# A change to a kernel

A Trainium2 kernel in raw Bass. Each change is traced through the code before it is run; then its result is given, and at the end why.

## The inputs

From the reference program:

~~~python
D_MODEL = 1024
BATCH = 1
SEQ = 512
DEPTH = 1
DEC_BATCH = 8
DEC_SEQ = 4
PAST_LEN = 512
PAGE_SIZE = 128
MIX_WIDTH = D_MODEL
HG_HEADS = 4
HG_DIM = (MIX_WIDTH // 2) // HG_HEADS
HG_WIDTH = HG_HEADS * HG_DIM
HG_CHUNK = 32
MB_HEADS = 8
MB_DIM = (MIX_WIDTH - HG_WIDTH) // MB_HEADS
MB_WIDTH = MB_HEADS * MB_DIM
MB_BLOCK = 256
MB_TOPK = 3
MB_QBLK = 64
IN_WIDTHS = (HG_WIDTH, HG_WIDTH, HG_WIDTH, HG_WIDTH, MB_WIDTH, MB_WIDTH, MB_WIDTH)
IN_PROJ = sum(IN_WIDTHS)
MEM_LEN = 256
XA_HEADS = 4
XA_DIM = D_MODEL // XA_HEADS
N_GROUPS = 4
EXP_PER_GROUP = 8
N_EXPERTS = N_GROUPS * EXP_PER_GROUP
EXP_TOPK = 2
D_EXPERT = D_MODEL
MOE_BLK = 128
RMS_EPS = 1e-6
kernel_name = 'hymba_hgrn2_moba_hmoe_step'
~~~

The reference program's inputs, by name, type and shape:

~~~text
x_prompt: float32 [1, 512, 1024]
x_sample: float32 [8, 4, 1024]
state_hgrn: float32 [1, 8, 4, 128, 128]
cache_moba_k: float32 [1, 40, 128, 8, 64]
cache_moba_v: float32 [1, 40, 128, 8, 64]
cache_mem_k: float32 [1, 8, 256, 4, 256]
cache_mem_v: float32 [1, 8, 256, 4, 256]
page_table: int32 [8, 4]
mem_prompt: float32 [1, 256, 1024]
g_mix: float32 [1, 1024]
w_in: float32 [1, 1024, 3584]
hg_lb: float32 [2, 512]
hg_norm: float32 [1, 128]
w_out: float32 [1, 1024, 1024]
g_cross: float32 [1, 1024]
g_mem: float32 [1, 1024]
w_xq: float32 [1, 1024, 1024]
w_xk: float32 [1, 1024, 1024]
w_xv: float32 [1, 1024, 1024]
w_xo: float32 [1, 1024, 1024]
g_ffn: float32 [1, 1024]
w_grp: float32 [1, 1024, 4]
b_grp: float32 [1, 4]
w_exp: float32 [1, 1024, 32]
b_exp: float32 [1, 32]
w1: float32 [1, 32, 1024, 1024]
w3: float32 [1, 32, 1024, 1024]
w2: float32 [1, 32, 1024, 1024]
g_final: float32 [1024]
~~~

## The kernel

This version passes the check below. Parts that the changes do not touch are left out, as marked.

~~~python
from contextlib import ExitStack
import numpy as np
import concourse.bass as bass
from concourse import mybir
F32 = mybir.dt.float32
U32 = mybir.dt.uint32
I32 = mybir.dt.int32
ACT = mybir.ActivationFunctionType
ALU = mybir.AluOpType
AX = mybir.AxisListType.X
P = 128
D = 1024
KC = D // P
SEQ = 512
NT = SEQ // P
NB, NQ = 8, 4
NS = NB * NQ
TOK = SEQ + NS
TILES = [(i, P) for i in range(NT)] + [(NT, NS)]
HG, HD = 4, 128
# ... lines 21 to 28 left out
NE = NG * EPG
# ... lines 30 to 60 left out
    sb = np.full((P, PAST + 2 * NS), NEG)
# ... lines 62 to 90 left out
def plan_jobs():
# ... lines 92 to 147 left out
    def keys_turned(what, b, engines="AVAV"):
# ... lines 149 to 202 left out
    for h in range(XH + 1):
# ... lines 204 to 206 left out
        if h:
            for k in range(MT):
                add("V", "XPT", h - 1, k)
            for c in range(2):
                add("A", "XOT", h - 1, c)
# ... lines 212 to 225 left out
    first_half("x2", [("XOsT", 1, 0), ("XOsT", 1, 1)])
    add("V", "x2", 1, LAST_HALF[0])
    for n, i in enumerate(LAST_HALF):
# ... lines 229 to 232 left out
        if n < NT:
            add("V", "x2", 1, LAST_HALF[n + 1])
# ... lines 235 to 250 left out
    def bank(self, *name):
        return self.psum[BANKS[self.number[name] % RING]]
    def wait_filled(self, eng, *name):
        eng.wait_ge(self.filled, self.number[name] + 1)
# ... lines 255 to 267 left out
        self.sem, self.n = sem, 0
# ... lines 269 to 274 left out
def step_kernel(nc, a):
    with ExitStack() as ctx:
        def sb(name, shape, dt=F32):
            return ctx.enter_context(nc.sbuf_tensor(name, shape, dt))
        def sem(name):
            return ctx.enter_context(nc.semaphore(name))
        ring = sb("ring", [P, 12, 2, D])
        r_x = sb("r_x", [P, 5 * D])
# ... lines 283 to 296 stand in the diff
        iota = sb("iota", [P, P])
        tokid = sb("tokid", [P, 5])
        steps = sb("steps", [P, 8])
# ... lines 300 to 307 left out
        hy0 = sb("hy0", [P, 5, HG])
        hnt = nt[:, :, 0:5 * HG].rearrange("p k (i h) -> p k i h", h=HG)
# ... lines 310 to 318 stand in the diff
        gates = sb("gates", [P, 2, 5])
        psum_t = ctx.enter_context(nc.psum_tensor("psum", [P, 8, 512], F32))
        psum = [psum_t[:, n, :] for n in range(8)]
        tok_rows = nc.dram_tensor("tok_rows", [TOK, D], F32, kind="Internal").ap()
        out_rows = nc.dram_tensor("out_rows", [NBLK * CAP, D], F32, kind="Internal").ap()
        def part(buf, at, *shape):
            n = int(np.prod(shape))
            v = buf[:, at:at + n]
            if len(shape) == 1:
                return v
            names = "abcd"[:len(shape)]
            kw = {c: s for c, s in zip(names[1:], shape[1:])}
            return v.rearrange(f"p ({' '.join(names)}) -> p {' '.join(names)}", **kw)
        alibi = part(early, 0, 2 * SEQ - P)
        sbias = part(early, 896, PAST + 2 * NS)
# ... lines 334 to 337 left out
        wslot = [part(flat, W0 + 4096 * n, KC, 512) for n in range(2)]
        xr = part(r_x, 0, 5, D)
        hT = part(r_h, 0, KC, TOK)
        mixT = part(r_mix, 0, KC, TOK)
        hn = [part(r_c, D * n, D) for n in range(2)]
        qh = part(r_c, 0, HG, TOK)
        fk = part(r_c, 4 * TOK, HG, TOK)
        mqT = part(r_c, 8 * TOK, 4, TOK)
        mkT = part(r_c, 12 * TOK, 4, TOK)
# ... lines 347 to 358 left out
            hgt[name] = part(flat, at, n)
            at += n
# ... lines 361 to 367 stand in the diff
        osq = part(r_mix, 0, 512)
        s0 = part(r_x, 0, NB, HG, HD)
        vhx = [part(r_c, (12 + n) * TOK, 4, HD) for n in range(2)]
        qx = part(r_mix, 512, HG, NB * NS)
# ... lines 372 to 375 left out
        kbuf = [part(r_h, 0, NPG, 512), part(r_c, 8 * TOK, NPG, 512), part(flat, TAIL + 4096, NPG, 512)]
# ... lines 377 to 379 left out
        sx = part(r_c, 0, PAST + NS)
        ptS = part(r_c, TOK, NPG, P)
        ptn = part(r_c, TOK + 512, P)
        osb = part(r_c, TOK + 512 + P, 512)
        qxm = part(flat, TAIL + 7168, 4, NB, 32)
        memx = part(flat, KV + 6144, MT, D)
        memT = part(r_h, 4 * TOK, KC, MEM)
        memk = [part(r_mix, 512, MT, 512), part(flat, KV + 5120, MT, 512)]
        memv = part(r_c, 4 * TOK, MT, D)
# ... lines 389 to 395 stand in the diff
        xvbuf = [part(flat, KV + 2048 * n, MT, D) for n in range(4)]
        xkT = [part(r_h, 2048 * n, KC, MEM) for n in range(2)]
# ... lines 398 to 400 left out
        qxx = part(flat, TAIL + 6144, KC, NB, 32)
# ... lines 402 to 410 left out
        for name, n in (("wr", KC * 40), ("bias", 40), ("lg", 40), ("m8", 8), ("gi", 1), ("ohg", NG), ("pr", NE),
# ... lines 412 to 424 left out
        i8 = sb("i8", [P, 2, 8], U32)
        lg, mt = rt["lg"], rt["mt"].rearrange("p (n k e) -> p n k e", n=5, k=2)
        ms, cs = (rt[name].rearrange("p (n e) -> p n e", n=5) for name in ("ms", "cs"))
# ... lines 428 to 438 stand in the diff
        J = Banks(nc, psum, sem)
        x_in = [sem(f"x{i}_in") for i in range(5)]
        gain0_in, gain_in = sem("gain0_in"), sem("gain_in")
        const_in = sem("const_in")
        ident_in = sem("ident_in")
        w_in = [sem(f"wslot{n}_in") for n in range(2)]
# ... lines 445 to 447 left out
        k_in = [sem(f"k{n}_in") for n in range(3)]
        v_in = sem("v_in")
        xk_in = [sem(f"xk{n}_in") for n in range(3)]
        xv_in = sem("xv_in")
        xr_in = [sem(f"xr{n}_in") for n in range(2)]
        rtw_in = sem("router_weights_in")
        rooted = sem("rooted")
        normed = sem("normed")
# ... lines 456 to 462 left out
        qx_done = sem("qx_done")
        sc_full, sc_free = sem("sample_scores_full"), sem("sample_scores_free")
# ... lines 465 to 470 stand in the diff
        ov_placed, ov_tabled, ov_routed = sem("overflow_placed"), sem("overflow_tabled"), sem("overflow_routed")
        stored_ids = sem("store_indices")
        out_mk, out_mv, out_s, out_memv = (sem(f"out_{n}") for n in ("mk", "mv", "s", "memv"))
# ... lines 474 to 478 left out
        wm_in = [sem(f"moe_w{r}_in") for r in range(6)]
        wm_odd_in = [sem(f"moe_odd_w{r}_in") for r in range(2)]
        wm_last_in = [sem(f"moe_last_down_w{q}_in") for q in range(2)]
        up_used, down_used = sem("moe_up_weights_used"), sem("moe_down_weights_used")
# ... lines 483 to 488 left out
        rows_in = [sem(f"out_rows{n}_in") for n in range(2)]
        late_in = [sem(f"late_rows{n}_in") for n in range(2)]
        moe_done, late_stored = sem("moe_done"), sem("late_stored")
        yg_in = [sem(f"yg{n}_in") for n in range(5)]
        fin_out = sem("fin_out")
        block = ctx.enter_context(nc.Block())
        CONSTS = [(ident, "c_ident"), (maskd, "c_maskd"), (masko, "c_masko"), (masks, "c_masks"),
# ... lines 496 to 503 left out
        def rows(i):
            return P if i < NT else NS
        def tok(i):
            return slice(P * i, P * i + rows(i))
        last = {"hf": ("hf", 4), "hq": ("hq", 4), "mk": ("mk", 4), "mq": ("mq", 4), "mv": ("mv", 4),
                "hi": ("hi", 4), "hg": ("hg", 4)}
        for n in range(2):
# ... lines 511 to 514 left out
            last[f"xo{n}"] = ("x2", n, (NT, LAST_HALF[-1])[n])
        w_moe = [a["w1"][0], a["w3"][0], a["w2"][0]]
        def moe_place(r, u):
# ... lines 518 to 523 stand in the diff
            return not isinstance(j, int) or 2 * j + c >= 2
        def moe_chunk(r, e):
            m, q = (r % 2, r // 2) if r < 4 else (2, r - 4)
            return w_moe[m][e][512 * q:512 * (q + 1), :].rearrange("(p a) n -> p a n", a=4)
# ... lines 528 to 532 left out
        def _(sp):
            for i in range(NT):
                sp.dma_start(xr[:, i, :], x_rows[:, i, :]).then_inc(x_in[i], 16)
                if i == 0:
                    sp.dma_start(gain[:, :], a["g_mix"].to_broadcast([P, D])).then_inc(gain0_in, 16)
            sp.dma_start(xr[0:NS, NT, :], x_samp).then_inc(x_in[NT], 16)
            def weights(tag):
# ... lines 540 to 544 left out
                if tag == "mk":
                    sp.dma_start(wslot[n % 2][:, 0:KC // 2, :], src[:, 0:KC // 2, :]).then_inc(w_first_in, 16)
                    sp.dma_start(wslot[n % 2][:, KC // 2:, :], src[:, KC // 2:, :]).then_inc(w_in[n % 2], 16)
# ... lines 548 to 570 left out
            sp.wait_ge(out_mv, 32)
# ... lines 572 to 593 left out
            J.wait_filled(sp, "XS", XH - 1, 1)
            mem_values(range(3, 4))
            J.wait_filled(sp, "XOs", 0, 1)
# ... lines 597 to 609 stand in the diff
            def first_weights(b, n, u, expert):
                for r in range(2):
                    sp.wait_ge(up_used, 4 * b + (4 * n + r - 7))
                    sp.dma_start(moe_place(r, u), moe_chunk(r, expert)).then_inc(moe_in(r, u), 16)
            def up_weights(b, n, expert):
                for r in range(2, 4):
                    sp.wait_ge(up_used, 4 * b + (4 * n + r - 3))
                    sp.dma_start(moe_place(r, 0), moe_chunk(r, expert)).then_inc(wm_in[r], 16)
            def down_weights(b, n, expert, parts=(4, 5)):
                for place, r in enumerate(parts):
                    if max(parts[:place + 1]) == r:
# ... lines 621 to 627 stand in the diff
                    up_weights(e, n + 1, e + (n + 1))
                    down_weights(e, n, e + n, (5, 4) if n else (4, 5))
            first_weights(0, NE - 1, 1, NE - 1)
            up_weights(0, NE - 2, NE - 2)
            down_weights(0, NE - 3, NE - 3)
            up_weights(0, NE - 1, NE - 1)
            down_weights(0, NE - 2, NE - 2)
            for q in range(2):
                sp.wait_ge(up_used, 4 * (NE - 2) + q + 1)
                sp.dma_start(moe_place(q, 0), moe_chunk(4 + q, NE - 1)).then_inc(wm_last_in[q], 16)
            sp.wait_ge(ov_routed, 1)
            n_ov = sp.value_load(ovi[0:1, 0:1], min_val=0, max_val=XBLK)
            with sp.If(n_ov > 0):
                sp.wait_ge(down_used, 2 * NE)
                with sp.Fori(0, XBLK // 2) as j:
                    with sp.If(2 * j < n_ov):
                        for u in range(2):
                            ex = sp.value_load(ovi[0:1, bass.ds(2 * j + (u + 1), 1)], min_val=0, max_val=NE - 1)
                            first_weights(2 * j, NE + u, u, ex)
                            up_weights(2 * j, NE + u, ex)
                            down_weights(2 * j, NE + u, ex)
            for i, r in TILES:
                sp.wait_ge(normed, 13 + i)
# ... lines 651 to 653 left out
        def _(pool):
# ... lines 655 to 662 left out
            pool.dma_start(ghn[:, :], a["hg_norm"].to_broadcast([P, HD])).then_inc(const_in, 16)
            pool.memset(zeros[:, :], 0.0).then_inc(p_step, 1)
            pool.wait_ge(p_step, 1)
            n = XBLK * CAP * D // P // P
            pool.dma_start(out_rows[NE * CAP:, :].rearrange("(p r) (c d) -> p (r c) d", p=P, d=P),
                           zeros[:, :].unsqueeze(1).to_broadcast([P, n, P])).then_inc(zeros_out, 16)
            pool.wait_ge(normed, 5)
            pool.memset(part(r_x, 0, 2048), 0.0).then_inc(zeroed, 1)
            pool.memset(part(flat, KV + 7 * TOK + 3 * P, 3 * SEQ), 0.0).then_inc(zeroed, 1)
            pool.memset(atts[:, :], 0.0).then_inc(zeroed, 1)
            for k in range(NE // XBLK):
                pool.dma_start(out_rows[XBLK * CAP * k:XBLK * CAP * (k + 1), :].rearrange("(p r) (c d) -> p (r c) d", p=P, d=P),
                               zeros[:, :].unsqueeze(1).to_broadcast([P, n, P])).then_inc(zeros_out, 16)
            pool.dma_start(gain[:, :], a["g_mem"].to_broadcast([P, D])).then_inc(gain_in, 16)
# ... lines 677 to 680 left out
            pool.wait_ge(normed, 7)
            pool.dma_start(gain[:, :], a["g_cross"].to_broadcast([P, D])).then_inc(gain_in, 16)
# ... lines 683 to 690 left out
            pool.dma_start(xr[0:NS, NT, :], x_samp).then_inc(xr_in[1], 16)
# ... lines 692 to 694 left out
            pool.dma_start(rt["bias"][:, 0:NG], a["b_grp"].to_broadcast([P, NG])).then_inc(rtw_in, 16)
            pool.dma_start(rt["bias"][:, 8:40], a["b_exp"].to_broadcast([P, NE])).then_inc(rtw_in, 16)
            pool.dma_start(store, a["c_store"]).then_inc(rtw_in, 16)
            pool.dma_start(gcol[:, 0, :], a["g_ffn"].rearrange("o (k p) -> p (o k)", p=P),
                           allow_slow_non_contiguous=True).then_inc(rtw_in, 16)
            pool.dma_start(gcol[:, 1, :].rearrange("p (q m) -> p q m", q=2),
# ... lines 701 to 709 stand in the diff
                    .then_inc(xk_in[b % 3], 16)
            pool.wait_ge(routed, 1)
            pool.wait_ge(rows_out[0], 48)
# ... lines 713 to 719 left out
            def store_rows(e):
# ... lines 721 to 724 left out
                pool.indirect_dma_start(half_rows, bass.IndirectOffsetOnAxis(ap=sidx[:, e:e + 1], axis=0), ys[e % 2], None,
                                        bounds_check=2 * NE * CAP - 1, oob_is_err=False).then_inc(rows_in[e % 2], 16)
            gather(0)
            gather(1)
# ... lines 729 to 734 stand in the diff
            for c in range(NE // 2, NBLK // 2):
                with pool.If(n_ov > 2 * c - NE):
                    gather(c)
# ... lines 738 to 746 left out
        def _(act):
# ... lines 748 to 754 left out
            def norm_root(n, src, junk=None):
                r = src.shape[0]
                rstd_root(n, src, D, hn[n % 2][0:r, :] if junk is None else junk)
            def evac(out, *name, view=None):
                J.wait_filled(act, *name)
                src = J.bank(*name)
                J.empties(act.activation(out, view(src) if view else src, ACT.Copy), *name)
            def sample_rows(*what):
                evac(srows[:, :], *what, "rows", view=lambda s: s[:, 0:P])
            def turned(what, i):
                evac(hT[:, 0:4, tok(i)], what, i, 0,
                     view=lambda s: s.rearrange("p (k t) -> p k t", k=4)[:, :, 0:rows(i)])
            def rows_evac(dst, what, i):
                if i < NT:
                    evac(dst, what, i)
                    return
                J.wait_filled(act, what, i)
                for n in range(4):
                    ins = act.activation(dst[0:NS, P * n:P * (n + 1)], J.bank(what, i)[NS * n:NS * (n + 1), 0:P], ACT.Copy)
# ... lines 774 to 788 left out
            act.dma_start(a["mk_sample"][0].rearrange("b t h d -> (b t) (h d)"), mkn[0:NS, NT, :]).then_inc(out_mk, 16)
# ... lines 790 to 838 left out
            for c in range(5):
                if c < 4:
                    evac(mkT[:, c, 0:SEQ], "mkT", c)
# ... lines 842 to 850 left out
            act.dma_start(a["mv_prompt"][0, 0].rearrange("(i p) h d -> p i (h d)", p=P), mv).then_inc(out_mv, 16)
            act.dma_start(a["mv_sample"][0].rearrange("b t h d -> (b t) (h d)"), mvs[:, :]).then_inc(out_mv, 16)
# ... lines 853 to 887 left out
            def turn_heads(i):
                evac(mixT[:, 0:HG, tok(i)], "hgT", i,
                     view=lambda s: s[:, 0:HG * rows(i)].rearrange("p (h t) -> p h t", h=HG))
# ... lines 891 to 907 left out
            def pair_out(p):
                probs_turned_of(2 * p)
                probs_turned_of(2 * p + 1)
                evac(mixT[:, 4 + p, 0:SEQ], "OT", p)
# ... lines 912 to 920 left out
            for i in range(MT):
                evac(memT[:, 0:4, P * i:P * (i + 1)], "memT", i, 0, view=lambda s: s.rearrange("p (k t) -> p k t", k=4))
            for p in range(MB // 2):
# ... lines 924 to 929 left out
                if p == 2:
                    for c in (0, 2):
                        evac(memkT[:, 2 * c:2 * c + 2, :], "memKT", c, view=lambda s: s.rearrange("p (k t) -> p k t", k=2))
# ... lines 933 to 943 left out
            act.dma_start(a["xv_prompt"][0, 0].rearrange("(i p) h d -> p i (h d)", p=P), memv).then_inc(out_memv, 16)
            def keys_turned(b):
                if b >= 2:
                    act.wait_ge(sc_full, b // 2)
                for c in (range(4) if b == 0 else (0, 2)):
                    evac(kT[b % 2][:, c, :], "KT", b, c)
# ... lines 950 to 952 left out
            def sample_probs(g):
                if g:
                    J.wait_filled(act, "Os", g - 1)
                evac(ptS, "Pt", g, view=lambda s: s.rearrange("p (j n) -> p j n", j=NPG))
            def sample_out(g):
                if g:
                    J.wait_filled(act, "OsT", g - 1)
                evac(osb, "Os", g)
# ... lines 961 to 1005 left out
            for h in range(XH + 1):
                if h < XH:
                    for i2 in range(2):
# ... lines 1009 to 1014 left out
                            if u == 0:
                                st.did(ins)
# ... lines 1017 to 1023 stand in the diff
                for c in (0, 2):
                    evac(xkT[b % 2][:, 2 * c:2 * c + 2, :], "XKT", b, c, view=lambda s: s.rearrange("p (k t) -> p k t", k=2))
            def mem_exps(g):
# ... lines 1027 to 1029 left out
            def mem_probs(g):
                if g:
                    J.wait_filled(act, "XOs", g - 1, 1)
                evac(xptS, "XPt", g, view=lambda s: s[:, 0:MT * P].rearrange("p (j n) -> p j n", j=MT))
            def mem_out(g):
                if g:
                    J.wait_filled(act, "XOsT", g - 1, 0)
                evac(xosb[:, 0, :], "XOs", g, 0)
# ... lines 1038 to 1049 left out
            for n, i in enumerate(LAST_HALF):
# ... lines 1051 to 1053 left out
                J.wait_emptied(act, "x2", 1, i)
# ... lines 1055 to 1057 left out
                act.activation(y0[0:rows(i), y], ss[0:rows(i), y], ACT.Abs_reciprocal_sqrt, scale=1.0 / D, bias=EPS)\
# ... lines 1059 to 1066 left out
            def rows_turned(j):
                act.wait_ge(xt_full, j + 1)
                for k in range(4):
                    ins = act.activation(xT[:, 4 + k, :], psum[1][:, P * k:P * (k + 1)], ACT.Copy, scale=gcol[:, 1, 4 + k:5 + k])
                ins.then_inc(xt_free, 1)
            def gate_exp(j, c):
                u = c % 2
                act.wait_ge(up_used, 8 * j + 4 * (c + 1))
                if reused(j, c):
                    act.wait_ge(up_free, 2 * j + (c - 1))
                act.activation(he[u], psum[2 + 2 * u], ACT.Exp, scale=-1.0).then_inc(up_exp, 1)
            def down(j, c, late=False):
                u = c % 2
                act.wait_ge(ht_full, 2 * j + (c + 1))
                act.activation(heT[u].rearrange("p c t -> p (c t)"), psum[6], ACT.Copy).then_inc(ht_free, 1)
                act.wait_ge(down_used, 4 * j + 2 * (c + 1))
                if not late:
                    if reused(j, c):
                        act.wait_ge(rows_in[u], 16 * (j if c >= 0 else j - 1))
                    act.activation(ys[u], psum[7], ACT.Copy).then_inc(y_free, 1)
                    return
                act.wait_ge(rows_in[u], 16 * (NE // 2))
                act.activation(ys[u], psum[7], ACT.Copy).then_inc(y_free, 1)
                act.wait_ge(y_free, 2 * j + (c + 1))
                for half in range(2):
                    act.dma_start(out_rows[bass.ds(2 * CAP * j + CAP * c, CAP), 512 * half:512 * (half + 1)],
                                  ys[u][CAP * half:CAP * (half + 1), :]).then_inc(late_in[u], 16)
# ... lines 1094 to 1127 left out
            for i, r in TILES:
                act.wait_ge(xr_new, i + 1)
                rstd_root(17 + i, xr[0:r, i, :], D, yg[i][0][0:r, :])
            act.wait_ge(out_mk, 32)
            act.wait_ge(out_mv, 32)
# ... lines 1133 to 1135 left out
            act.wait_ge(out_memv, 16)
# ... lines 1137 to 1139 left out
        def _(dve):
# ... lines 1141 to 1144 left out
            def evac(out, *name, view=None):
                J.wait_filled(dve, *name)
                src = J.bank(*name)
                J.empties(dve.tensor_copy(out, view(src) if view else src), *name)
# ... lines 1149 to 1153 left out
            def norm_scale(n, src, out):
# ... lines 1155 to 1157 left out
                dve.scalar_tensor_tensor(out=out, in0=src, scalar=y, in1=gain[0:r, :], op0=ALU.mult, op1=ALU.mult)\
                    .then_inc(normed, 1)
            def turned(what, i):
                evac(hT[:, 4:8, tok(i)], what, i, 1,
                     view=lambda s: s.rearrange("p (k t) -> p k t", k=4)[:, :, 0:rows(i)])
# ... lines 1163 to 1195 left out
            def decayed(h):
# ... lines 1197 to 1226 left out
                if h == 3:
                    dve.wait_ge(gain_in, 16)
# ... lines 1229 to 1418 left out
            def add_rows(tag, half, i):
# ... lines 1420 to 1423 left out
                else:
                    for n in range(4):
                        c = slice(P * n, P * (n + 1))
                        ins = dve.tensor_tensor(x[:, c], x[:, c], J.bank(tag, half, i)[NS * n:NS * (n + 1), 0:P], ALU.add)
# ... lines 1428 to 1461 left out
            dve.wait_ge(gain_in, 32)
# ... lines 1463 to 1483 left out
            for h in range(XH + 1):
# ... lines 1485 to 1490 left out
                if h:
                    for k in range(MT):
                        if h >= 3:
                            J.wait_filled(dve, "XOT", h - 3, 1)
                        evac(xpt[(h - 1) % 2][:, k, :], "XPT", h - 1, k)
# ... lines 1496 to 1504 left out
            v(dve.memset(part(flat, TAIL + 6144, KC * NB * 32), 0.0))
# ... lines 1506 to 1510 left out
            def mem_keys_turned(b):
                if b >= 2:
                    dve.wait_ge(sc_full, NB // 2 + b // 2)
                for c in (1, 3):
                    evac(xkT[b % 2][:, 2 * c:2 * c + 2, :], "XKT", b, c, view=lambda s: s.rearrange("p (k t) -> p k t", k=2))
# ... lines 1516 to 1521 left out
            def mem_out(g):
                if g:
                    J.wait_filled(dve, "XOsT", g - 1, 1)
                evac(xosb[:, 1, :], "XOs", g, 1)
            def mem_out_turned(g):
                for half in range(2):
                    J.wait_filled(dve, "XOsT", g, half)
# ... lines 1529 to 1535 stand in the diff
            for b in range(4):
                mem_keys_turned(b)
# ... lines 1538 to 1550 left out
            def lists(r, n):
                return iota[0:r, 0:n].unsqueeze(1).to_broadcast([r, 2, n])
            def row_scale(n):
# ... lines 1554 to 1557 left out
                v(dve.scalar_tensor_tensor(out=tmp[0], in0=mean, scalar=D * EPS, in1=root, op0=ALU.add, op1=ALU.mult))
                v(dve.scalar_tensor_tensor(out=tmp[1], in0=tmp[0], scalar=-0.5 / D, in1=root, op0=ALU.mult, op1=ALU.mult))
                dve.scalar_tensor_tensor(out=tmp[2], in0=tmp[1], scalar=1.5, in1=root, op0=ALU.add, op1=ALU.mult)\
                    .then_inc(scaled, 1)
            def experts_picked(n):
# ... lines 1563 to 1577 left out
                v(dve.tensor_tensor(pr, lg[0:r, 8:40].rearrange("p (g e) -> p g e", g=NG),
                                    ohg.unsqueeze(2).to_broadcast([r, NG, EPG]), ALU.mult))
# ... lines 1580 to 1583 left out
                v(dve.scalar_tensor_tensor(out=eid[0:r, :, i], in0=gi.to_broadcast([r, 2]), scalar=float(EPG),
                                           in1=R["ek"][0:r, :], op0=ALU.mult, op1=ALU.add))
                v(dve.tensor_tensor(m[0:r, :, i, :], lists(r, NE), eid[0:r, :, i].unsqueeze(2).to_broadcast([r, 2, NE]),
# ... lines 1587 to 1591 left out
                elif n < NT:
# ... lines 1593 to 1599 left out
            def rows_placed(n):
# ... lines 1601 to 1604 left out
                ins = dve.tensor_tensor(mrk, m[0:r, :, i, :], J.bank("rank", n)[0:r, 0:NE].unsqueeze(1)
                                        .to_broadcast([r, 2, NE]), ALU.mult)
# ... lines 1607 to 1609 left out
                dve.tensor_tensor(ohr[0:r, n, :, :], lists(r, CAP), rk[0:r, :, i].unsqueeze(2).to_broadcast([r, 2, CAP]),
# ... lines 1611 to 1616 left out
            dve.tensor_tensor(wr, wr, gcol[:, 0, :].unsqueeze(2).to_broadcast([P, KC, 40]), ALU.mult).then_inc(wr_done, 1)
            first_half("x2", lambda: mem_out_turned(1))
            for n, i in enumerate(LAST_HALF):
                add_rows("x2", 1, i)
# ... lines 1621 to 1633 left out
            v(dve.tensor_tensor(stmp, store[:, NE:2 * NE], R["cnt"], ALU.is_ge))
            dve.scalar_tensor_tensor(out=sidx, in0=stmp, scalar=float(NONE), in1=store[:, 0:NE], op0=ALU.mult, op1=ALU.add)\
# ... lines 1636 to 1641 left out
            v(dve.tensor_tensor(big, R["cnt"].unsqueeze(2).to_broadcast([P, NE, 8]),
# ... lines 1643 to 1647 left out
            v(dve.tensor_tensor(b5, R["rk"].unsqueeze(2).to_broadcast([P, 10, 8]),
                                steps[:, :].unsqueeze(1).to_broadcast([P, 10, 8]), ALU.is_ge))
# ... lines 1650 to 1652 left out
            v(dve.tensor_tensor(tmp, R["m"].rearrange("p (a n) -> p a n", a=10),
                                R["ovs"].unsqueeze(1).to_broadcast([P, 10, NE]), ALU.mult))
# ... lines 1655 to 1663 left out
            v(dve.tensor_tensor(ohs, iota[:, NE:NBLK].unsqueeze(1).to_broadcast([P, 10, XBLK]),
                                R["sk"].unsqueeze(2).to_broadcast([P, 10, XBLK]), ALU.is_equal))
            for k in range(2):
                o5 = ohs[:, 5 * k:5 * k + 5, :]
                ins = dve.tensor_tensor(o5, o5, tokid[:, :].unsqueeze(2).to_broadcast([P, 5, XBLK]), ALU.mult)
            v(ins)
            dve.tensor_tensor(R["ohr"].rearrange("p (a n) -> p a n", n=CAP),
                              iota[:, 0:CAP].unsqueeze(1).to_broadcast([P, 10, CAP]),
                              R["rr"].unsqueeze(2).to_broadcast([P, 10, CAP]), ALU.is_equal).then_inc(ov_placed, 1)
# ... lines 1673 to 1680 left out
            def overflow_routed():
                cmp = R["cmp"].rearrange("p (s e) -> p s e", s=XBLK)
                v(dve.tensor_tensor(cmp[0:1], R["ove"][0:1, :].unsqueeze(1).to_broadcast([1, XBLK, NE]),
                                    iota[0:1, 0:XBLK].unsqueeze(2).to_broadcast([1, XBLK, NE]), ALU.is_le))
# ... lines 1685 to 1690 left out
            def rows_turned(j):
                dve.wait_ge(xt_full, j + 1)
                dve.tensor_tensor(xT[:, 0:4, :], psum[0].rearrange("p (k t) -> p k t", k=4),
                                  gcol[:, 1, 0:4].unsqueeze(2).to_broadcast([P, 4, P]), ALU.mult).then_inc(xt_free, 1)
            def gated_product(j, c):
# ... lines 1696 to 1698 left out
                dve.tensor_scalar(he[u], he[u], 1.0, None, ALU.add).then_inc(dve_moe, 1)
                dve.wait_ge(dve_moe, step + 1)
                dve.reciprocal(he[u], he[u]).then_inc(dve_moe, 1)
                dve.wait_ge(dve_moe, step + 2)
                dve.tensor_tensor(he[u], he[u], psum[2 + 2 * u], ALU.mult).then_inc(dve_moe, 1)
# ... lines 1704 to 1706 left out
                dve.tensor_tensor(h2[u], he[u], psum[3 + 2 * u], ALU.mult).then_inc(up_free, 1)
# ... lines 1708 to 1726 left out
            dve.wait_ge(gain_in, 48)
# ... lines 1728 to 1741 left out
        def _(pe):
            def turn(what, i, n, ready, rows_src=None):
                r = rows(i)
                pe.wait_ge(normed, ready)
                src = hn[n % 2] if rows_src is None else rows_src
# ... lines 1747 to 1751 left out
                                           ident[0:r, 0:r])
                    J.fills(ins, what, i, half)
            def weights(tag):
# ... lines 1755 to 1764 stand in the diff
                w = weights(what if not key else f"xq{key[0]}")
                for c in chunks:
                    if c == rows_at:
# ... lines 1768 to 1771 left out
                    if c < 4:
                        for k in range(KC):
                            ins = pe.matmul(s, w[:, k, P * c:P * (c + 1)], hT[:, k, 0:SEQ], start=(k == 0), stop=(k == KC - 1))
# ... lines 1775 to 1778 left out
            def rows_of(name, i, w, lhs, inside={}):
                J.wait_free(pe, *name)
                if i == NT:
                    J.fills(quarters(J.bank(*name), i, w, lhs), *name)
                    return
# ... lines 1784 to 1790 stand in the diff
            def weights_inside(h):
                pe.wait_ge(head_ready, h + 1)
                J.wait_free(pe, "attd", h)
                s = J.bank("attd", h)
                for i in range(NT):
                    ins = pe.matmul(s[:, tok(i)], hgt["kd"][:, tok(i)], hgt["qd"][:, tok(i)], start=True, stop=True)
# ... lines 1797 to 1799 left out
                for j in range(3):
                    for i in range(NT):
                        c = slice(P * j + NS * i, P * j + NS * (i + 1))
                        pe.matmul(s[:, c], kb[j][:, tok(i)], hgt["qo"][:, c], start=True, stop=True)
                ins = pe.matmul(s[NS * h:NS * (h + 1), 3 * P:3 * P + NS], hgt["kd"][:, SEQ:TOK], hgt["qd"][:, SEQ:TOK],
# ... lines 1805 to 1823 left out
            for c in range(5):
                J.wait_free(pe, "mkT", c)
                s = J.bank("mkT", c)
                for n in range(4):
                    if c < 4:
                        ins = pe.transpose(s[:, P * n:P * (n + 1)], mkn[:, n, P * c:P * (c + 1)], ident[:, :])
                    else:
                        ins = pe.transpose(s[:, NS * n:NS * (n + 1)], mkn[0:NS, NT, P * n:P * (n + 1)], ident[0:NS, 0:NS])
# ... lines 1832 to 1846 left out
            for h in range(HG):
                J.wait_free(pe, "kdn", h)
                for i in range(NT):
                    ins = pe.transpose(J.bank("kdn", h)[:, tok(i)], fk[:, h, tok(i)], ident[:, :])
                J.fills(ins, "kdn", h)
            J.wait_free(pe, "kds")
            for h in range(HG):
                ins = pe.matmul(J.bank("kds")[NS * h:NS * (h + 1), 0:P], fk[:, h, SEQ:TOK], ident[:, :], start=True, stop=True,
# ... lines 1855 to 1866 left out
            def mem_job(n, i):
                w = weights(MEM_TAGS[n])
                J.wait_free(pe, "mem", n, i)
                for k in range(KC):
                    ins = pe.matmul(J.bank("mem", n, i), memT[:, k, P * i:P * (i + 1)], w[:, k, :], start=(k == 0), stop=(k == KC - 1))
# ... lines 1872 to 2093 left out
            for h in range(XH + 1):
# ... lines 2095 to 2102 left out
                if h:
# ... lines 2104 to 2111 left out
                    for c in range(2):
                        J.wait_free(pe, "XOT", g, c)
# ... lines 2114 to 2180 left out
            def stream_turned(n):
                i = LAST_HALF[n]
                r = rows(i)
                J.wait_emptied(pe, "x2", 1, i)
# ... lines 2185 to 2191 left out
            def logit(n):
# ... lines 2193 to 2198 left out
                for k in range(KC):
                    ins = pe.matmul(J.bank("logit", i)[0:rows(i), 0:40], hT[:, k, tok(i)], wr[:, k, :], start=(k == 0), stop=(k == KC - 1))
# ... lines 2201 to 2232 left out
            first_half("x2", "xo", oT, lambda: mem_out_turned(1), ("XOsT", 1, 1))
            w = weights("xo1")
            for n, i in enumerate(LAST_HALF):
                rows_of(("x2", 1, i), i, w, oT, {} if n == 0 else {0: lambda: ranked_and_turned(n - 1), 3: lambda: logit(n - 1),
# ... lines 2237 to 2248 left out
            def rows_turned(j):
                pe.wait_ge(xg_in, 16 * j + 16)
                for k in range(KC):
                    ins = pe.transpose(psum[k // 4][:, P * (k % 4):P * (k % 4 + 1)], every_fourth(xg, k), ident[:, :])
                ins.then_inc(xt_full, 1)
            def up(j, c):
                u = c % 2
                if c == 0:
                    pe.wait_ge(xt_free, 2 * j + 2)
                if reused(j, c):
# ... lines 2259 to 2274 stand in the diff
                u = c % 2
                first = isinstance(j, int) and 2 * j + c == 0
                pe.wait_ge(up_free, 2 * j + (c + 1))
                if not first:
                    pe.wait_ge(ht_free, 2 * j + c)
                for n in range(4):
                    ins = pe.transpose(psum[6][:, P * n:P * (n + 1)], every_fourth(h2[u], n), ident[:, :])
                ins.then_inc(ht_full, 1)
                pe.wait_ge(ht_free, 2 * j + (c + 1))
                if not first:
                    pe.wait_ge(y_free, 2 * j + c)
                for q in range(2):
                    if last:
                        pe.wait_ge(wm_last_in[q], 16)
                    elif late:
                        pe.wait_ge(wm_in[4 + q], 32 * j + 16 * c)
                    else:
                        pe.wait_ge(wm_in[4 + q], 32 * j + 16 * (c + 1))
                    place = moe_place(q, 0) if last else moe_place(4 + q, u)
                    for kk in range(4):
                        k = 4 * q + kk
                        for half in range(2):
                            ins = pe.matmul(psum[7][CAP * half:CAP * (half + 1), :],
                                            heT[u][:, k % 4, CAP * (k // 4):CAP * (k // 4 + 1)],
                                            place[:, kk, 512 * half:512 * (half + 1)],
                                            start=(k == 0), stop=(k == KC - 1), skip_group_check=True)
# ... lines 2301 to 2340 left out
INS = ["x_prompt", "x_sample", "state_hgrn", "cache_moba_k", "cache_moba_v", "cache_mem_k", "cache_mem_v", "page_table",
       "mem_prompt", "g_mix", "w_in", "hg_lb", "hg_norm", "w_out", "g_cross", "g_mem", "w_xq", "w_xk", "w_xv", "w_xo",
       "g_ffn", "w_grp", "b_grp", "w_exp", "b_exp", "w1", "w3", "w2", "g_final"]
def kernel(**inputs):
# ... lines 2345 to 2348 left out
    arrays["g_final"] = arrays["g_final"].reshape(1, D)
# ... lines 2350 to 2357 left out
~~~

## The check

Each version is built for the chip and then run in the instruction-level simulator with its race detector on. The run must end, and the outputs must be finite and agree with the reference within bounds. A version can fail by a data race, a semaphore race, a deadlock, NaN or inf, wrong values, a read of memory that it has not written, or a refusal by the build. The simulator fills memory that was never written with NaN and refuses most reads of bytes that still belong to an earlier tile. The race detector takes semaphore waits and drains, with what follows from them, as order. Queue order serves between TensorE's matmuls and transposes, except in the row-tile case below; on another engine it does not order a compute instruction's write after an earlier compute instruction's read, whatever the distance. It also counts as data races, when nothing orders them, two engines on one PSUM bank and 32-partition quadrant, reads included; two matmuls from different row tiles of one tiling mode into one bank and quadrant; and two Pool instructions in which different Q7 cores both read or both write the same 16 partitions, the cores being counted from each operand's start partition. A wait on an engine's compute instruction covers its earlier compute instructions. Most reads of SBUF or PSUM bytes last written under another tensor's name are refused, padding included.

## Change 1, to the kernel above

~~~diff
--- before.py
+++ after.py
@@ -283,14 +283,15 @@
         r_h = sb("r_h", [P, KC * TOK])
         r_mix = sb("r_mix", [P, KC * TOK])
         r_c = sb("r_c", [P, 16 * TOK])
-        gain = sb("gain", [P, D])
+        spare = sb("spare", [P, 2 * D])
+        gain = spare[:, 0:D]
         ident = sb("ident", [P, P])
-        maskd = sb("maskd", [P, SEQ])
+        maskd = spare[:, D:D + SEQ]
         early = sb("early", [P, 2400])
         masks = sb("masks", [P, NS])
         bsel = sb("bsel", [P, NB])
         gcol = sb("gcol", [P, 2, KC])
-        mvs = sb("mvs", [NS, 512])
+        mvs = spare[0:NS, D + SEQ:2 * D]
         srows = sb("srows", [P, P])
         before = sb("before", [P, P])
         ones = sb("ones", [P, P])
@@ -310,9 +311,10 @@
         dl = sb("dl", [P, HG, NCH + NB])
         stat = sb("stat", [P, 4, 2 * NT])
         table = sb("table", [P, NBLK // 2], U32)
-        sidx = maskd[:, 0:NE].bitcast(U32)
-        store = maskd[:, NE:3 * NE]
-        stmp = maskd[:, 3 * NE:4 * NE]
+        atts = sb("atts", [P, HG * NS])
+        sidx = atts[:, 0:NE].bitcast(U32)
+        store = atts[:, NE:3 * NE]
+        stmp = atts[:, 3 * NE:4 * NE]
         zeros = sb("zeros", [P, P])
         yidx = sb("yidx", [P, 2, 5], U32)
         ovi = sb("ovi", [1, 1 + XBLK], I32)
@@ -361,7 +363,6 @@
         assert at <= TAIL
         hgt["kd"] = hgt["bc"]
         kb = [hgt["k1"], hgt["k2"], hgt["k3"]]
-        atts = sb("atts", [P, HG * NS])
         att = part(r_x, 0, HG, SEQ)
         state = part(r_x, 2048, 6, HG, HD)
         kdn = part(r_h, 0, NT, HG, HD)
@@ -389,7 +390,8 @@
         memkT = part(flat, KV + 6144, KC, MEM)
         hnx = [part(r_c, 8 * TOK + D * n, D) for n in range(2)]
         qT = part(r_mix, 0, KC, TOK)
-        oT = part(r_c, 8 * TOK, KC, TOK)
+        oT = part(r_c, 8 * TOK, NT, KC, P)
+        oT_tiles = [part(r_c, 8 * TOK + D * i, KC, P) for i in range(NT)] + [part(r_c, 8 * TOK + NT * D, KC, NS)]
         xp = [part(r_h, 1024 * n, NT, MEM) for n in range(2)]
         xpt = [part(r_h, 2048 + 1024 * n, MT, SEQ) for n in range(2)]
         xkbuf = [part(flat, TAIL + 2048 * n, MT, D) for n in range(3)]
@@ -428,11 +430,11 @@
         ohr = rt["ohr"].rearrange("p (n k t) -> p n k t", n=5, k=2)
         wr = rt["wr"].rearrange("p (k n) -> p k n", k=KC)
         xg = part(r_c, 0, D)
-        xT = part(r_c, 2048, KC, P)
-        he = [part(r_c, 3072 + 512 * n, 512) for n in range(2)]
-        h2 = [part(r_c, 4096 + 512 * n, 512) for n in range(2)]
-        heT = [part(r_c, 5120 + 512 * n, 4, P) for n in range(2)]
-        ys = [part(r_c, 6144 + 512 * n, 512) for n in range(2)]
+        xT = part(r_c, 1024, KC, P)
+        heT = [part(r_c, 2048 + 512 * n, 4, P) for n in range(2)]
+        ys = [part(r_c, 3072 + 512 * n, 512) for n in range(2)]
+        he = [part(r_c, 8 * TOK + 512 * n, 512) for n in range(2)]
+        h2 = [part(r_c, 8 * TOK + 1024 + 512 * n, 512) for n in range(2)]
         yg = [[part(b, at, D) for b, at in pair] for pair in
               (((r_c, 0), (r_c, D)), ((r_c, 2 * D), (r_c, 3 * D)), ((r_c, 4 * D), (r_c, 5 * D)),
                ((r_c, 6 * D), (r_c, 7 * D)), ((r_h, 0), (r_h, D)))]
@@ -465,6 +467,7 @@
         ss_max, ss_exp, ss_prob = sem("ss_max"), sem("ss_exp"), sem("ss_prob")
         xs_max, xs_exp, xs_prob = sem("xs_max"), sem("xs_exp"), sem("xs_prob")
         xr_new = sem("xr_new")
+        first_in = {n: sem(f"moe_first_w{n}_in") for n in (2, 3)}
         r_exp_in, r_exp = sem("router_exp_in"), sem("router_exp")
         scaled, wr_done = sem("row_scales"), sem("router_weights_scaled")
         picked, placed, tabled, routed = sem("picked"), sem("placed"), sem("tabled"), sem("routed")
@@ -518,6 +521,10 @@
             if u == 0 or r >= 2:
                 return ring[:, 2 * r:2 * r + 2, :, :].rearrange("p a b n -> p (a b) n")
             return part(r_mix if r else r_h, 0, 4, D)
+        pairs_of_rows = {2: (part(r_c, 2048, 2, D), part(spare, 0, 2, D)),
+                         3: (part(r_c, 8 * TOK, 2, D), part(r_c, 8 * TOK + 2 * D, 2, D))}
+        def first_row(r, kk):
+            return pairs_of_rows[r][kk // 2][:, kk % 2, :]
         def moe_in(r, u):
             return wm_odd_in[r] if u and r < 2 else wm_in[r]
         def reused(j, c):
@@ -597,13 +604,24 @@
             mem_values(range(4, 8))
             J.wait_filled(sp, "XOs", 1, 1)
             for r in range(2, 6):
-                sp.dma_start(moe_place(r, 0), moe_chunk(r, 0)).then_inc(wm_in[r], 16)
+                sp.dma_start(moe_place(r, 0), moe_chunk(r, int(r < 4))).then_inc(wm_in[r], 16)
+            sp.wait_ge(out_mv, 32)
+            for n in range(2):
+                sp.dma_start(pairs_of_rows[2][n], moe_chunk(2, 0)[:, 2 * n:2 * n + 2, :]).then_inc(first_in[2], 16)
             J.wait_filled(sp, "XOsT", 1, 1)
             sp.dma_start(moe_place(1, 1), moe_chunk(1, 1)).then_inc(moe_in(1, 1), 16)
-            for half in range(2):
+            def slot_of(half):
                 J.wait_filled(sp, *last[f"xo{half}"])
                 r = WPOS[f"xo{half}"] % 2
                 sp.dma_start(moe_place(r, 0), moe_chunk(r, 0)).then_inc(wm_in[r], 16)
+            def behind_output(i):
+                J.wait_filled(sp, "x2", 1, i)
+                sp.dma_start(first_row(3, i), moe_chunk(3, 0)[:, i, :]).then_inc(first_in[3], 16)
+            slot_of(0)
+            for i in range(NT):
+                if i == NT - 1:
+                    slot_of(1)
+                behind_output(i)
             J.wait_filled(sp, "logit", LAST_HALF[-1])
             sp.wait_ge(xg_in, 16)
             sp.dma_start(moe_place(0, 1), moe_chunk(0, 1)).then_inc(moe_in(0, 1), 16)
@@ -621,7 +639,6 @@
                         sp.wait_ge(down_used, 2 * b + (2 * n + r - 5))
                     sp.dma_start(moe_place(r, 0), moe_chunk(r, expert)).then_inc(wm_in[r], 16)
             first_weights(0, 2, 0, 2)
-            up_weights(0, 1, 1)
             with sp.Fori(1, NE - 3, 2) as e:
                 for n in range(2):
                     first_weights(e, n + 2, 1 - n, e + (n + 2))
@@ -701,9 +718,6 @@
                            a["g_ffn"].rearrange("o (q p m) -> p (o q) m", q=2, m=4),
                            allow_slow_non_contiguous=True).then_inc(rtw_in, 16)
             for b in range(NB):
-                if b == 3:
-                    pool.wait_ge(normed, 12)
-                    pool.dma_start(gain[:, :], a["g_final"].to_broadcast([P, D])).then_inc(gain_in, 16)
                 if b >= 3:
                     J.wait_filled(pool, "XKT", b - 3, 3)
                 pool.dma_start(xkbuf[b % 3], a["cache_mem_k"][0][b].rearrange("(m p) h d -> p m (h d)", p=P))\
@@ -729,6 +743,9 @@
             for e in range(NE):
                 if e % 2 == 0 and 2 <= e // 2 + 1 < NE // 2:
                     gather(e // 2 + 1)
+                if e == NE - 1:
+                    pool.wait_ge(up_used, 4)
+                    pool.dma_start(gain[:, :], a["g_final"].to_broadcast([P, D])).then_inc(gain_in, 16)
                 store_rows(e)
             pool.wait_ge(ov_routed, 1)
             n_ov = pool.value_load(ovi[0:1, 0:1], min_val=0, max_val=XBLK)
@@ -1017,7 +1034,8 @@
                         J.empties(ins, "XS", h, i2)
                 if h:
                     for c in range(2):
-                        evac(oT[:, 2 * (h - 1) + c, 0:SEQ], "XOT", h - 1, c)
+                        evac(oT[:, :, 2 * (h - 1) + c, :], "XOT", h - 1, c,
+                             view=lambda s: s.rearrange("p (i t) -> p i t", i=NT))
             def mem_keys_turned(b):
                 if b >= 2:
                     act.wait_ge(sc_full, NB // 2 + b // 2)
@@ -1529,7 +1547,7 @@
                     s = J.bank("XOsT", g, half).rearrange("p (c b m) -> p c b m", c=4, b=4)
                     for h in (2 * half, 2 * half + 1):
                         for u in range(2):
-                            ins = dve.tensor_copy(oT[:, 2 * h + u, SEQ + 16 * g:SEQ + 16 * (g + 1)]
+                            ins = dve.tensor_copy(oT_tiles[NT][:, 2 * h + u, 16 * g:16 * (g + 1)]
                                                   .rearrange("p (b t) -> p b t", b=4),
                                                   s[:, 2 * (h % 2) + u, :, NQ * h:NQ * (h + 1)])
                     J.empties(ins, "XOsT", g, half)
@@ -1755,10 +1773,12 @@
                 n = WPOS[tag]
                 pe.wait_ge(w_in[n % 2], 16 * (n // 2 + 1))
                 return wslot[n % 2]
+            def rows_at(lhs, i):
+                return oT_tiles[i] if lhs is oT else lhs[:, :, tok(i)]
             def quarters(s, i, w, lhs):
                 for k in range(KC):
                     for n in range(4):
-                        ins = pe.matmul(s[NS * n:NS * (n + 1), 0:P], lhs[:, k, tok(i)], w[:, k, P * n:P * (n + 1)],
+                        ins = pe.matmul(s[NS * n:NS * (n + 1), 0:P], rows_at(lhs, i)[:, k, :], w[:, k, P * n:P * (n + 1)],
                                         start=(k == 0), stop=(k == KC - 1), skip_group_check=True)
                 return ins
             def features_out(what, *key, chunks=range(5), rows_at=0):
@@ -1784,7 +1804,7 @@
                 for k in range(KC):
                     if name == ("mk", 0) and k == KC // 2:
                         weights("mk")
-                    ins = pe.matmul(J.bank(*name), lhs[:, k, tok(i)], w[:, k, :], start=(k == 0), stop=(k == KC - 1))
+                    ins = pe.matmul(J.bank(*name), rows_at(lhs, i)[:, k, :], w[:, k, :], start=(k == 0), stop=(k == KC - 1))
                     if k in inside:
                         inside[k]()
                 J.fills(ins, *name)
@@ -2259,16 +2279,20 @@
                     pe.wait_ge(up_free, 2 * j + (c - 1))
                 for q in range(2):
                     for m in range(2):
-                        if q == 0:
+                        first = isinstance(j, int) and (j, c, q) == (0, 0, 1)
+                        if first:
+                            pe.wait_ge(first_in[2 + m], (32, 64)[m])
+                        elif q == 0:
                             pe.wait_ge(moe_in(m, u), 16 * j + 16)
                         else:
-                            pe.wait_ge(wm_in[2 * q + m], 32 * j + 16 * (c + 1))
+                            pe.wait_ge(wm_in[2 + m], 32 * j + 16 * c)
                         for kk in range(4):
                             k = 4 * q + kk
                             for half in range(2):
                                 ins = pe.matmul(psum[2 + 2 * u + m][CAP * half:CAP * (half + 1), :],
                                                 xT[:, k, CAP * u:CAP * (u + 1)],
-                                                moe_place(2 * q + m, u)[:, kk, 512 * half:512 * (half + 1)],
+                                                (first_row(2 + m, kk) if first else moe_place(2 * q + m, u)[:, kk, :])
+                                                [:, 512 * half:512 * (half + 1)],
                                                 start=(k == 0), stop=(k == KC - 1), skip_group_check=True)
                         ins.then_inc(up_used, 1)
             def down(j, c, last=False, late=False):
~~~

### Trace

1. Hunks in order.
   - `spare` [P, 2048] replaces `gain` (0:1024), `maskd` (1024:1536) and `mvs` (partitions 0:32, 1536:2048).
   - `atts` is declared earlier and now carries `sidx`, `store`, `stmp`.
   - `oT` becomes tile-major in `r_c`; `oT_tiles` is new.
   - `xT`, `heT`, `ys`, `he`, `h2` move inside `r_c`.
   - `first_in[2]`, `first_in[3]`, `pairs_of_rows` and `first_row` are new.
   - SP loads expert 1's second up chunks first, expert 0's into the new places, and `up_weights(0, 1, 1)` goes.
   - Pool's g_final load moves from b == 3 to e == NE-1, waiting `up_used` 4.
   - Three `oT` accessors change (ACT, DVE, PE).
   - PE `up` takes a first branch, and its `wm_in` target drops by 16.

2. Sizes. `spare` holds 1024+512+512 = 2048 columns, so the SBUF total does not grow. `atts` has HG*NS = 4*32 = 128 columns, and 4*NE = 128: `sidx` 0:32, `store` 32:96, `stmp` 96:128. With TOK = 544, `r_c` is 8704 wide. `oT` starts at 4352 and runs to 8448; the sample tile is KC*32 = 256, ending at 8704 exactly. No access runs out.

3. Does the new `oT` agree between writers and readers? ACT writes `oT[:, :, 2 * (h - 1) + c, :]`, [128,4,128], from a bank viewed as `p i t`. Tile i, chunk k lies at 4352+1024i+128k, which is `oT_tiles[i][:, k, :]`. DVE writes sample columns 16g to 16g+15 of `oT_tiles[NT]`, 32 in all. PE picks tiles by `lhs is oT`, and the printed calls pass that same object. `features_out` has a parameter `rows_at`, but `quarters` resolves the name in the enclosing PE function. The values agree.

4. Row loads behind the output. `first_row(3, i)` sits at 4352+1024i, exactly `oT_tiles[i]` for i = 0..3. Is tile i still to be read? `J.wait_filled(sp, "x2", 1, i)` comes after half 0 of every tile and half 1 of tile i. The Trainium skill's TensorE page states that matmuls start and complete in program order, so both reads are over. The sample tile at 8448 is untouched. The order of LAST_HALF is not printed, but any order only lengthens a wait: none of these fills needs a later SP load.

5. Semaphore totals. `first_in[2]` gets two DMAs, 32; PE waits 32. `first_in[3]` gets four, 64; PE waits 64. These are full totals, so the DMA page's warning about two transfers sharing one semaphore (an early count standing in for unfinished data) does not bite. For place r = 2 or 3, expert 1 is now load number 1: PE waits 32j+16c, which is 16 for (0,1), 32 for expert 2, and 16e in general. Overflow experts also follow one load fewer. Places 4 and 5 still take expert 0 first because `int(r < 4)` is 0, and `down` is unchanged.

6. The removed `up_weights(0, 1, 1)` carried waits `up_used` 3 and 4, protecting expert 0's chunks in places 2 and 3. Those places now hold expert 1 from the start. The next load there is `up_weights(1, 1, 2)`, waiting 4+4+2-3 = 7 and 8: the third and fourth groups of expert 1. A middle trip e = 3, n = 1 waits 12+8+r-3 = 19 and 20, the end of expert 4, before loading expert 5. Correct.

7. Overwriting `spare`. SP loads the second pair into all 2048 columns after "XOs", 1, 1 and `out_mv` 32. The last `gain` read is the fifth cross norm (`normed` 12), on which the cross queries rest. `maskd` served HGRN earlier. PE reads of `mvs` precede XOs on PE, and its output DMA is covered by 16+16 = 32. `store` has left `maskd`, so the router does not read clobbered data.

8. g_final goes into `spare` 0:1024 at e = 31 after `up_used` 4. Group 3 reads `first_row(2, 2)` and `first_row(2, 3)`; group 4 completes later, so these reads are done. `gain_in` still climbs 16, 32, 48, and the DVE's wait for 48 follows. The removed `normed` 12 wait guarded only `gain`; `xkbuf` keeps its XKT wait. No cycle: the wait needs only expert 0.

9. New MoE places. `he` 4352:5376 and `h2` 5376:6400 lie on rows 0 and 1 of `first_row(3)`. `gate_exp(0, 0)` waits `up_used` 4 before writing `he[0]`, and `h2[0]` comes after that exponential. `heT` 2048:3072 and `ys` 3072:4096 lie on `first_row(2)`; ACT waits `ht_full` 1, raised by a PE transpose behind all of up(0,0). `xT` 1024:2048 does not meet `xg` 0:1024. The final `yg` gathers need every expert's stored rows, so these buffers' readers are upstream. Pool's own waits there are left out.

10. Is `r_c` 2048:4096 free when SP loads the first pair? `memv` occupies 2176:4224. Its PE reads come before XOs(1,1). It is also read by the output DMA raising `out_memv`, and the added wait is for `out_mv`, another semaphore. The old kernel wrote `xT` at 2048:3072 over the same bytes, so some wait for `out_memv` before MoE is needed, or one that covers that store. The only printed wait is ACT's at the end; SP's lines 548 to 570 and 572 to 593 are left out. This stays open, and the places of `xptS` and `xosb` are unprinted too.

11. `atts` as the router's store: `store` is loaded after `normed` 7 and after the `xr` reload, whose bytes 4096:5120 of `r_x` held HGRN `state`, so HGRN's reads of `atts` should be finished. Its exact wait lies in lines 683 to 694, left out. All names share one tensor, so no foreign-name read arises. PE operands are SBUF, outputs PSUM, and DMAs touch SBUF only.

12. Weighing. Every printed count and overlap closes. The riskiest new access is SP's load over `r_c` 2048:4096: its PE readers close by `J.wait_filled(sp, "XOs", 1, 1)`, while its output DMA rests on an unprinted wait. If that wait sits only on a compute engine near MoE, a data race results. The forecast is a pass, with a data race as the main alternative.

Verdict before the run: it passes the check (chance of passing: 64 in 100).

### Result

The version failed with a data race.

~~~text
RaceCondition: Single-core race (core 0)
WRITE(r_c) without proper synchronization with prior op READ(r_c) that updates out_memv to 16, but this WRITE only waited on out_memv >= 0. Both are SDMA packets (numbered per (queue, engine) ring, over the whole run, in the order their producers registered them): prior is packets on HWDGE queue of Activation (qActDynamicHW) engines 0,1,2,3,4,5,6,7,8,9,10,11,12,13,14,15 (#7 on engine 0); current is packets on HWDGE queue of SP (qSPDynamicHW) engines 0,1,2,3,4,5,6,7,8,9,10,11,12,13,14,15 (#100 on engine 0): different DMA queues, and nothing but a waited semaphore orders packets across queues. R [cut]
Prior Instruction I-1860 : ACT DMACopy wait:S[dve_emptied]>=79 out=[dt.float32@xv_prompt_set:[[1024, 128], [131072, 2], [1, 1024]]] in=[dt.float32@r_c_set+2176:[[8704, 128], [1024, 2], [1, 1024]]] queue=qActDynamicHW mode=Copy oob_is_err=True cce_op=AluOpType.bypass single_packet=False ant_dge_precooked=True  update:S[out_memv]+=16
Current Instruction I-728 :  SP DMACopy wait:S[out_mv]>=32 out=[dt.float32@r_c_set+2048:[[8704, 128], [1, 2048]]] in=[dt.float32@w1_set+524288:[[4096, 128], [1, 2048]]] queue=qSPDynamicHW mode=Copy oob_is_err=True cce_op=AluOpType.bypass single_packet=False ant_dge_precooked=True  update:S[moe_first_w2_in]+=16
~~~

## Trying a fix

Step 10 found it: prior I-1860 reads `memv` (`r_c` 2176:4224) and raises `out_memv` to 16; current I-728 writes 2048:4096 after only `out_mv` 32. SP already waits `out_mv` 32 at line 570, which covers `mvs`, so the added wait should name `out_memv`, 16.

~~~diff
--- before.py
+++ after.py
@@ -606,5 +606,5 @@
             for r in range(2, 6):
                 sp.dma_start(moe_place(r, 0), moe_chunk(r, int(r < 4))).then_inc(wm_in[r], 16)
-            sp.wait_ge(out_mv, 32)
+            sp.wait_ge(out_memv, 16)
             for n in range(2):
                 sp.dma_start(pairs_of_rows[2][n], moe_chunk(2, 0)[:, 2 * n:2 * n + 2, :]).then_inc(first_in[2], 16)
~~~

The single `out_memv` transfer gives exactly 16, so all of its reads end before either pair is loaded. ACT issues it before cross attention, upstream of XOs(1,1), so no cycle arises. The other pair lands in `spare`, and `first_row(3, i)` starts at 4352, past `memv`. What remains is a second race hidden by the first, perhaps on the unprinted places of `xptS` or `xosb`; a pass is likely. Chance of passing: 86 in 100.

The patched version passed the check.

The pass bears out the cause: with `sp.wait_ge(out_memv, 16)` the race is gone and no second fault shows. The patch cures it, and the patched version was not run on a chip. The load of the `spare` pair, which does not touch `memv`, now waits for that store too. Dropping the second `out_mv` wait rests on SP's printed one. That wait is line 571 of the first kernel, not line 570 as the try says. The one hunk was tested as a whole.

## Why change 1 failed

The Trainium skill's DMA page gives the rule: DMAs from different queues are ordered only by a completion semaphore that is waited for, up to its full count. `J.wait_filled(sp, "XOs", 1, 1)` orders PE's work up to that fill and what PE's own waits cover; the message shows that the end of the store is not among it. Before the change `xT` was written over the same bytes much later; what ordered that is not printed.

On a chip the output could be wrong too: were the store late, weights could land in `xv_prompt`. How often is not run.

The trace in hindsight. Step 10 found the buffer, the store and the missing semaphore, then inferred from the old kernel that "some wait for `out_memv` before MoE is needed", or one that covers that store, in lines left out, and left the point open. A wait good enough for the old `xT`, written at MoE start, need not guard an SP load moved far ahead of it. No printed SP line before the load waits on `out_memv`; the one printed wait is ACT's, after the MoE.

Step 12 says that "Every printed count and overlap closes", which is false: the overlap with `memv` closes on no printed wait, as steps 10 and 12 themselves say. It still puts the pass first.

Steps 4 and 5 hold, and the patched version's pass agrees with them: the row loads behind the output and the `first_in` totals needed no repair.

To carry over. When a DMA load is moved earlier onto bytes that another queue's store still reads, check that the load comes after a wait that covers that store, as one for its own completion semaphore does, made by the issuing engine or by an engine whose later work it waits for. A wait for the engine that computed with those bytes, or for a different store, need not cover it.
